# A change to a kernel

A Trainium2 kernel in Tile for eight cores. Each change is traced through the code before it is run; then its result is given, and at the end why.

## The inputs

From the reference program:

~~~python
D_MODEL = 1024
BATCH = 1
SEQ = 2048
DEPTH = 1
CHUNK = 64
Q_BLOCK = 128
N_MIXERS = 3
D_FF = 4 * D_MODEL
EPS = 1e-6
A_HEADS = 8
A_HEAD_DIM = D_MODEL // (2 * A_HEADS)
A_V_DIM = 2 * A_HEAD_DIM
POOL_WINDOWS = (2, 4, 8, 16)
POOL_GROUP = D_MODEL // len(POOL_WINDOWS)
C_HEADS = 8
C_HEAD_DIM = D_MODEL // C_HEADS
C_KV_HEADS = 2
IDX_HEADS = 8
IDX_DIM = 64
TOPK_MAX = 256
C_SPLIT_SIZES = (C_HEADS * C_HEAD_DIM, C_KV_HEADS * C_HEAD_DIM, C_KV_HEADS * C_HEAD_DIM,
                 IDX_HEADS * IDX_DIM, IDX_DIM, IDX_HEADS)
C_IN = sum(C_SPLIT_SIZES)
kernel_name = "hybrid_diffattn_pool_dsa_trunk"
_drawn_inputs = setup_float32
def setup_float32(seed: int = 0) -> dict:
    key = jax.random.key(0)
    ks = jax.random.split(key, 24)
    f32 = jnp.float32
    nA, nB, nC = _n_layers_of(0), _n_layers_of(1), _n_layers_of(2)
    def w(k, shape, fan_in, gain=1.0):
        return jax.random.normal(k, shape, f32) * (gain * fan_in ** -0.5)
    def g(k, shape):
        return 1.0 + 0.02 * jax.random.normal(k, shape, f32)
    def lam(k, shape):
        return 0.1 * jax.random.normal(k, shape, f32)
    return {
        "x": jax.random.normal(ks[0], (BATCH, SEQ, D_MODEL), f32),
        "norm1_g": g(ks[1], (DEPTH, D_MODEL)),
        "norm2_g": g(ks[2], (DEPTH, D_MODEL)),
        "a_w_in": w(ks[3], (nA, D_MODEL, 3 * D_MODEL), D_MODEL),
        "a_q_norm_g": g(ks[4], (nA, A_HEAD_DIM)),
        "a_k_norm_g": g(ks[5], (nA, A_HEAD_DIM)),
        "a_lambda_q1": lam(ks[6], (nA, A_HEAD_DIM)),
        "a_lambda_k1": lam(ks[7], (nA, A_HEAD_DIM)),
        "a_lambda_q2": lam(ks[8], (nA, A_HEAD_DIM)),
        "a_lambda_k2": lam(ks[9], (nA, A_HEAD_DIM)),
        "a_subln_g": g(ks[10], (nA, A_V_DIM)),
        "a_w_out": w(ks[11], (nA, A_HEADS * A_V_DIM, D_MODEL), A_HEADS * A_V_DIM, 0.5),
        "b_w_group": w(ks[12], (nB, len(POOL_WINDOWS), POOL_GROUP, POOL_GROUP), POOL_GROUP),
        "b_scale": g(ks[13], (nB, D_MODEL)),
        "c_w_in": w(ks[14], (nC, D_MODEL, C_IN), D_MODEL),
        "c_q_norm_g": g(ks[15], (nC, C_HEAD_DIM)),
        "c_k_norm_g": g(ks[16], (nC, C_HEAD_DIM)),
        "c_w_out": w(ks[17], (nC, C_HEADS * C_HEAD_DIM, D_MODEL), C_HEADS * C_HEAD_DIM, 0.5),
        "mlp_w1": w(ks[18], (DEPTH, D_MODEL, D_FF), D_MODEL),
        "mlp_w2": w(ks[19], (DEPTH, D_FF, D_MODEL), D_FF, 0.5),
    }
def setup_float32(seed=0):
    import zlib
    import numpy as np
    out = dict(_drawn_inputs(seed))
    spreads = {}
    factors = {'norm1_g': 3.651,
     'norm2_g': 4.854,
     'a_q_norm_g': 7.743,
     'a_k_norm_g': 6.673,
     'a_lambda_q1': 5.427,
     'a_lambda_k2': 8.0,
     'a_subln_g': 6.43}
    for name, (base, spread) in spreads.items():
        noise = np.random.default_rng([zlib.crc32(name.encode()), seed]).standard_normal(out[name].shape)
        drawn = base * np.exp(spread * noise) if base else spread * noise
        out[name] = __import__('jax').numpy.asarray(drawn.astype(out[name].dtype))
    for name, factor in factors.items():
        out[name] = (out[name] * factor).astype(out[name].dtype)
    return out
def setup_inputs():
    return {k: jnp.asarray(v).astype(jnp.bfloat16) for k, v in setup_float32(0).items()}
~~~

## The kernel

This version passes the check below.

~~~python
from contextlib import ExitStack
import concourse.bass as bass
import concourse.tile as tile
from concourse import mybir
from concourse.kernels.custom_comms.mesh import (
    tile_mesh_allgather_device,
    tile_mesh_alltoall_device,
)
from concourse.masks import make_identity
F32 = mybir.dt.float32
BF = mybir.dt.bfloat16
FH = mybir.dt.float16
AF = mybir.ActivationFunctionType
OP = mybir.AluOpType
AX = mybir.AxisListType
GROUPS = [list(range(8))]
EPS = 1e-6
NEG = -1.0e30
OFFLOAD = {}
PBUFS = 24
def input_shard_spec():
    return {}
def kernel(tc, ins, outs):
    nc = tc.nc
    x = ins["x"][0]
    w_in = ins["a_w_in"][0].rearrange("(t p) f -> p t f", p=128)
    w_out = ins["a_w_out"][0].rearrange("(t p) f -> p t f", p=128)
    w1d = ins["mlp_w1"][0].rearrange("(t p) f -> p t f", p=128)
    w2d = ins["mlp_w2"][0].rearrange("(t p) f -> p t f", p=128)
    out = outs[0][0]
    es = ExitStack()
    pid = nc.scalar.partition_id()
    with es, tc.manual_schedule(engines={mybir.EngineType.Pool}):
        cp = es.enter_context(tc.sbuf_pool(name="const", bufs=1))
        wp = es.enter_context(tc.sbuf_pool(name="wts", bufs=1))
        qes = ExitStack()
        qp = qes.enter_context(tc.sbuf_pool(name="qkv", bufs=1))
        nc.scalar.preload_act_table_set("natural_log_exp_and_others")
        xT = qp.tile([128, 8, 2048], BF, name="xT")
        wqt = qp.tile([128, 4, 384], F32, name="raw", bufs=2)
        wq = wqt[:].rearrange("p a b -> p (a b)").bitcast(BF).rearrange("p (t f) -> p t f", f=384)
        ws = qp.tile([128, 8, 384], FH, name="ws")
        g1 = cp.tile([128, 8], BF, name="g1")
        xres = cp.tile([128, 2, 1024], BF, name="xres")
        nc.scalar.dma_start(
            out=xres[:, 0:1, :], in_=x.rearrange("(b q) f -> q b f", b=2)[bass.ds(pid * 128, 128), 0:1, :]
        )
        nc.scalar.dma_start(
            out=xres[:, 1:2, :], in_=x.rearrange("(b q) f -> q b f", b=2)[bass.ds(pid * 128, 128), 1:2, :]
        )
        for j in range(3):
            nc.scalar.dma_start(
                out=wq[:, :, j * 128 : (j + 1) * 128],
                in_=w_in[:, :, bass.ds(pid * 128 + j * 1024, 128)],
            )
        nc.sync.dma_start(out=g1[:], in_=ins["norm1_g"][0].rearrange("(t p) -> p t", p=128))
        mine = cp.tile([128, 2], F32, name="mine")
        allsq = cp.tile([128, 8, 2], F32, name="allsq")
        xsq = qp.tile([128, 2, 1024], BF, name="xsq")
        for p in range(2):
            nc.scalar.activation(
                out=xsq[:, p, :], in_=xres[:, p, :], func=AF.Square, accum_out=mine[:, p : p + 1]
            )
        with tc.collective(replica_groups=GROUPS, shared_outs=[allsq[:]], sems=2) as cc:
            recv_sem, sent_sem = cc.sems
            inc = cc.remote_dma_broadcast_einops(
                allsq[:], mine[:], remote_sem=recv_sem, local_sem=sent_sem, repeat="R p f -> S p R f"
            )
            cc.wait_inc(recv_sem, inc, acquire=[allsq[:]])
            cc.wait_inc(
                sent_sem, nc.gpsimd.remote_dma_broadcast_local_sem_inc, acquire_for_writing=[mine[:]],
                block_collective=True,
            )
        sent = nc.gpsimd.memset(mine[:], 0.0)
        def load_x(a, b):
            d = nc.sync.dma_start_transpose(out=xT[:, :, a:b], in_=x[a:b, :])
            after(sent, d)
            return d
        def after(first, then):
            tc.add_manual_dep(
                then.ins, first.ins.name,
                mybir.DependencyInfo(mybir.DependencyClass.Sync, mybir.DependencyReason.DATA),
                reason="loads in the order of their need",
            )
        load_x(0, 128)
        gq = cp.tile([128, 1], BF, name="gq")
        gk = cp.tile([128, 1], BF, name="gk")
        for half in range(2):
            sl = slice(half * 64, half * 64 + 64)
            nc.gpsimd.dma_start(out=gq[sl, :], in_=ins["a_q_norm_g"].rearrange("o p -> p o"))
            nc.gpsimd.dma_start(out=gk[sl, :], in_=ins["a_k_norm_g"].rearrange("o p -> p o"))
        load_x(128, 256)
        for c in range(1, 8):
            lastx = load_x(c * 256, c * 256 + 256)
        gs = cp.tile([128, 1], BF, name="gs")
        lq = cp.tile([128, 4, 64], BF, name="lq")
        g2 = cp.tile([128, 1024], BF, name="g2")
        nc.gpsimd.dma_start(out=gs[:], in_=ins["a_subln_g"].rearrange("o p -> p o"))
        for j, n in enumerate(("a_lambda_q1", "a_lambda_k1", "a_lambda_q2", "a_lambda_k2")):
            nc.gpsimd.dma_start(out=lq[:, j, :], in_=ins[n][0].partition_broadcast(128))
        def late_loads():
            after(lastx, nc.sync.dma_start(out=g2[:], in_=ins["norm2_g"][0].partition_broadcast(128)))
        ident = cp.tile([128, 128], BF, name="ident")
        make_identity(nc, ident[:])
        identh = cp.tile([128, 128], FH, name="identh")
        nc.vector.tensor_copy(out=identh[:], in_=ident[:])
        ones = cp.tile([128, 1], BF, name="ones")
        nc.vector.memset(ones[:], 1.0)
        maskL = cp.tile([128, 128], BF, name="maskL")
        maskR = cp.tile([128, 128], BF, name="maskR")
        sel = cp.tile([128, 128], BF, name="sel")
        nc.gpsimd.memset(maskL[:], 0.0)
        nc.gpsimd.memset(maskR[:], 0.0)
        nc.gpsimd.memset(sel[:], 0.0)
        for r in (0, 64):
            nc.gpsimd.memset(maskL[r : r + 1, 0:64], 1.0)
            nc.gpsimd.memset(maskR[r : r + 1, 64:128], NEG)
            nc.gpsimd.memset(sel[r : r + 1, :], 1.0)
        epsc = cp.tile([128, 1], F32, name="epsc")
        nc.vector.memset(epsc[:], EPS)
        gqk = cp.tile([128, 1], F32, name="gqk")
        nc.vector.tensor_tensor(out=gqk[:], in0=gq[:], in1=gk[:], op=OP.mult)
        nc.vector.tensor_scalar(out=gqk[:], in0=gqk[:], scalar1=0.125, scalar2=None, op0=OP.mult)
        g1f = cp.tile([128, 8], F32, name="g1f")
        nc.vector.tensor_copy(out=g1f[:], in_=g1[:])
        for t in range(8):
            if t % 8 < 5:
                nc.vector.tensor_scalar(
                    out=ws[:, t, :], in0=wq[:, t, :], scalar1=g1f[:, t : t + 1], scalar2=None, op0=OP.mult
                )
            else:
                nc.scalar.activation(out=ws[:, t, :], in_=wq[:, t, :], func=AF.Copy, scale=g1f[:, t : t + 1])
        gsub = cp.tile([128, 1], F32, name="gsub")
        lprod = cp.tile([128, 2, 64], F32, name="lprod")
        lsum = cp.tile([128, 2], F32, name="lsum")
        lexp = cp.tile([128, 2], F32, name="lexp")
        cvec = cp.tile([128, 2], F32, name="cvec")
        def lambdas():
            nc.vector.tensor_scalar(out=gsub[:], in0=gs[:], scalar1=0.8, scalar2=None, op0=OP.mult)
            lqv = lq[:].rearrange("p (a b) d -> p a b d", b=2)
            nc.vector.tensor_tensor(out=lprod[:], in0=lqv[:, :, 0, :], in1=lqv[:, :, 1, :], op=OP.mult)
            nc.vector.tensor_reduce(out=lsum[:], in_=lprod[:], op=OP.add, axis=AX.X)
            nc.scalar.activation(out=lexp[:], in_=lsum[:], func=AF.Exp)
            nc.vector.memset(cvec[:], 1.0)
            nc.vector.scalar_tensor_tensor(
                out=cvec[:, 1:2], in0=lexp[:, 1:2], scalar=-0.2, in1=lexp[:, 0:1],
                op0=OP.add, op1=OP.subtract,
            )
        aes = ExitStack()
        at = aes.enter_context(tc.sbuf_pool(name="attn1", bufs=1, side="right"))
        psM = es.enter_context(tc.psum_pool(name="psM", bufs=2))
        psS = es.enter_context(tc.psum_pool(name="psS", bufs=2))
        psA = es.enter_context(tc.psum_pool(name="psA", bufs=2))
        qT = at.tile([128, 2048], FH, name="qT")
        kT = at.tile([128, 2048], FH, name="kT")
        vx = at.tile([128, 16, 132], BF, name="vx")
        nc.gpsimd.memset(vx[:, :, 128:129], 1.0)
        raws, ssqs = {}, {}
        rst = cp.tile([128, 4, 16], F32, name="rst")
        def rowstats():
            nc.vector.tensor_scalar(
                out=rst[:, 0, :].rearrange("p (b r) -> p b r", b=2), in0=allsq[:].rearrange("p r b -> p b r"),
                scalar1=1.0 / 1024, scalar2=EPS, op0=OP.mult, op1=OP.add,
            )
            nc.vector.tensor_scalar(out=rst[:, 1, :], in0=rst[:, 0, :], scalar1=EPS, scalar2=None, op0=OP.mult)
            nc.scalar.activation(out=rst[:, 2, :], in_=rst[:, 0, :], func=AF.Ln)
            nc.scalar.activation(out=rst[:, 3, :], in_=rst[:, 2, :], func=AF.Exp, scale=-0.5)
        def project(c):
            raw = raws[c] = qp.tile([128, 4, 384], F32, name="raw", bufs=2)
            ssq = ssqs[c] = qp.tile([128, 4, 4], F32, name="ssq", bufs=2)
            for t in range(4):
                i = c * 4 + t
                ps = psA.tile([128, 512], F32, name="acc")
                for d in range(8):
                    nc.tensor.matmul(
                        ps[:, 0:384], lhsT=xT[:, d, i * 128 : (i + 1) * 128], rhs=ws[:, d, :],
                        start=d == 0, stop=d == 7,
                    )
                nc.scalar.copy(out=raw[:, t, :], in_=ps[:, 0:384])
                sq = qp.tile([128, 256], BF, name="sq", bufs=2)
                nc.scalar.activation(out=sq[:], in_=ps[:, 0:256], func=AF.Square)
                nc.vector.tensor_reduce(
                    out=ssq[:, t, :], in_=sq[:].rearrange("p (a b) -> p a b", b=64), op=OP.add, axis=AX.X
                )
                yield
        def normalize(c):
            raw, ssq = raws[c], ssqs[c]
            st = qp.tile([128, 3, 16], F32, name="st", bufs=2)
            nc.vector.scalar_tensor_tensor(
                out=st[:, 0, :].rearrange("p (a b) -> p a b", b=4), in0=ssq[:], scalar=1.0 / 64,
                in1=rst[:, 1, c * 4 : c * 4 + 4].unsqueeze(2).broadcast_to([128, 4, 4]), op0=OP.mult, op1=OP.add,
            )
            nc.scalar.activation(out=st[:, 1, :], in_=st[:, 0, :], func=AF.Ln)
            nc.scalar.activation(out=st[:, 2, :], in_=st[:, 1, :], func=AF.Exp, scale=-0.5)
            yield
            pq = psA.tile([128, 2, 512], FH, name="acc")
            for t in range(4):
                i = c * 4 + t
                qk = qp.tile([128, 4, 64], FH, name="qk", bufs=2)
                nc.vector.tensor_tensor(
                    out=qk[:], in0=raw[:, t, 0:256].rearrange("p (a b) -> p a b", b=64),
                    in1=st[:, 2, t * 4 : t * 4 + 4].unsqueeze(2).broadcast_to([128, 4, 64]), op=OP.mult,
                )
                qkf = qk[:].rearrange("p a b -> p (a b)")
                nc.tensor.transpose(pq[:, 0, t * 128 : (t + 1) * 128], qkf[:, 0:128], identh[:])
                nc.tensor.transpose(pq[:, 1, t * 128 : (t + 1) * 128], qkf[:, 128:256], identh[:])
            nc.scalar.activation(
                out=qT[:, c * 512 : (c + 1) * 512], in_=pq[:, 0, :], func=AF.Copy, scale=gqk[:]
            )
            nc.scalar.copy(out=kT[:, c * 512 : (c + 1) * 512], in_=pq[:, 1, :])
            for t in range(4):
                nc.gpsimd.tensor_scalar(
                    out=vx[:, c * 4 + t, 0:128], in0=raw[:, t, 256:384], scalar1=rst[:, 3, c * 4 + t : c * 4 + t + 1], scalar2=None,
                    op0=OP.mult,
                )
            yield
        stages = [at.tile([128, 8, 128], BF, name=f"stage{p}") for p in range(2)]
        recv = [cp.tile([128, 8, 128], BF, name=f"recv{p}") for p in range(2)]
        P = {}
        mT = {}
        nqs = [at.tile([128, 4, 128], BF, name=f"nq{b}") for b in range(2)]
        for b in range(2):
            nc.gpsimd.memset(nqs[b][:], 0.0)
        def maxes(g):
            nq = nqs[g % 2]
            for t in range(4):
                i = 4 * g + t
                W = (i + 1) * 128
                nch = (W + 511) // 512
                cm = at.tile([128, 2, 4], F32, name="cm", bufs=2)
                nof = OFFLOAD.get(g, 0)
                if nof:
                    sb = at.tile([128, 2, 2, 512], BF, name="sb", bufs=2)
                for c in range(nch):
                    w = min(512, W - c * 512)
                    ps = [psM.tile([128, 512], F32, name="mx") for m in range(2)]
                    for m in range(2):
                        r = slice(m * 64, m * 64 + 64)
                        nc.tensor.matmul(
                            ps[m][:, 0:w], lhsT=qT[r, i * 128 : (i + 1) * 128], rhs=kT[r, c * 512 : c * 512 + w],
                            start=True, stop=True, skip_group_check=True,
                        )
                    if c == nch - 1:
                        for m in range(2):
                            r = slice(m * 64, m * 64 + 64)
                            nc.tensor.matmul(
                                ps[m][:, w - 128 : w], lhsT=maskL[r, :], rhs=maskR[r, :], start=False, stop=True,
                                skip_group_check=True,
                            )
                    if c < nof:
                        for m in range(2):
                            nc.scalar.copy(out=sb[:, c, m, :], in_=ps[m][:])
                        if c == nof - 1:
                            for k in range(1, nof):
                                nc.vector.tensor_tensor(out=sb[:, 0], in0=sb[:, 0], in1=sb[:, k], op=OP.max)
                            for h in (256, 128):
                                nc.vector.tensor_tensor(
                                    out=sb[:, 0, :, 0:h], in0=sb[:, 0, :, 0:h], in1=sb[:, 0, :, h : 2 * h], op=OP.max
                                )
                    else:
                        for m in range(2):
                            nc.vector.tensor_reduce(
                                out=cm[:, m, c : c + 1], in_=ps[m][:, 0:w], op=OP.max, axis=AX.X
                            )
                    yield
                if nof:
                    nc.vector.tensor_reduce(out=cm[:, :, nof - 1], in_=sb[:, 0, :, 0:128], op=OP.max, axis=AX.X)
                nqv = nq[:, t, :].rearrange("p (a b) -> p a b", b=64)[:, :, 0]
                nc.vector.tensor_reduce(out=nqv, in_=cm[:, :, max(0, nof - 1) : nch], op=OP.max, axis=AX.X, negate=True)
            pm = psA.tile([128, 4, 128], BF, name="acc")
            for t in range(4):
                nc.tensor.transpose(pm[:, t, :], nq[:, t, :], ident[:])
            mT[g] = at.tile([128, 4, 128], BF, name="mT", bufs=2)
            nc.scalar.copy(out=mT[g][:], in_=pm[:])
            yield
        def scores(g):
            mr = mT[g][:].rearrange("p a b -> p (a b)")
            for j in range(4 * g + 4):
                off = max(0, j - 4 * g) * 128
                ps = psS.tile([128, 2, 512], F32, name="s")
                for m in range(2):
                    r = slice(m * 64, m * 64 + 64)
                    nc.tensor.matmul(
                        ps[:, m, off:512], lhsT=kT[r, j * 128 : (j + 1) * 128],
                        rhs=qT[r, g * 512 + off : (g + 1) * 512],
                        start=True, stop=False, skip_group_check=True,
                    )
                for m in range(2):
                    r = slice(m * 64, m * 64 + 64)
                    nc.tensor.matmul(
                        ps[:, m, off:512], lhsT=sel[r, :], rhs=mr[r, off:512],
                        start=False, stop=True, skip_group_check=True,
                    )
                if j >= 4 * g:
                    for m in range(2):
                        r = slice(m * 64, m * 64 + 64)
                        nc.tensor.matmul(
                            ps[:, m, off : off + 128], lhsT=maskR[r, :], rhs=maskL[r, :],
                            start=False, stop=True, skip_group_check=True,
                        )
                pt = at.tile([128, 2, 512], BF, name="P", bufs=PBUFS)
                nc.scalar.activation(out=pt[:, :, off:512], in_=ps[:, :, off:512], func=AF.Exp)
                P[g, j] = pt
                yield
        def values(g):
            o = at.tile([128, 4, 128], F32, name="o", bufs=2)
            for t in range(4):
                i = 4 * g + t
                po = psA.tile([128, 512], F32, name="acc")
                for m in range(2):
                    for j in range(i + 1):
                        nc.tensor.matmul(
                            po[:, m * 132 : m * 132 + 129], lhsT=P[g, j][:, m, t * 128 : (t + 1) * 128],
                            rhs=vx[:, j, 0:129], start=j == 0, stop=j == i,
                        )
                    if m == 0:
                        yield
                pv = po[:, 0:264].rearrange("p (a b) -> p a b", b=132)
                rl = at.tile([128, 2], F32, name="rl", bufs=2)
                nc.vector.reciprocal(out=rl[:], in_=pv[:, :, 128])
                o1 = at.tile([128, 128], F32, name="o1", bufs=2)
                nc.vector.tensor_scalar(
                    out=o1[:], in0=pv[:, 1, 0:128], scalar1=rl[:, 1:2], scalar2=cvec[:, 1:2],
                    op0=OP.mult, op1=OP.mult,
                )
                nc.vector.scalar_tensor_tensor(
                    out=o[:, t, :], in0=pv[:, 0, 0:128], scalar=rl[:, 0:1], in1=o1[:], op0=OP.mult, op1=OP.add
                )
                yield
            osq = at.tile([128, 4, 128], F32, name="osq", bufs=1)
            nc.gpsimd.tensor_tensor(out=osq[:], in0=o[:], in1=o[:], op=OP.mult)
            ost = at.tile([128, 3, 4], F32, name="ost", bufs=2)
            nc.vector.tensor_reduce(out=ost[:, 0, :], in_=osq[:], op=OP.add, axis=AX.X)
            nc.scalar.activation(out=ost[:, 1, :], in_=ost[:, 0, :], func=AF.Ln, scale=1.0 / 128, bias=epsc[:])
            nc.scalar.activation(out=ost[:, 2, :], in_=ost[:, 1, :], func=AF.Exp, scale=-0.5)
            on = at.tile([128, 4, 128], BF, name="on", bufs=2)
            nc.gpsimd.tensor_tensor(
                out=on[:], in0=o[:], in1=ost[:, 2, :].unsqueeze(2).broadcast_to([128, 4, 128]), op=OP.mult
            )
            yield
            pot = psA.tile([128, 4, 128], BF, name="acc")
            for t in range(4):
                nc.tensor.transpose(pot[:, t, :], on[:, t, :], ident[:])
            t0 = g % 2 * 4
            nc.vector.tensor_scalar(
                out=stages[g // 2][:, t0 : t0 + 4, :], in0=pot[:], scalar1=gsub[:], scalar2=None, op0=OP.mult
            )
        wo = wp.tile([128, 8, 1024], BF, name="wo")
        w1 = [wp.tile([128, 8, 2048], BF, name="w1a"), None]
        chain = []
        late_loads()
        def load(out, in_):
            d = nc.sync.dma_start(out=out, in_=in_)
            after(chain[-2] if len(chain) >= 2 else lastx, d)
            chain.append(d)
        for j in range(4):
            load(wo[:, j * 2 : j * 2 + 2, :], w_out[:, j * 2 : j * 2 + 2, :])
        for j in range(8):
            load(w1[0][:, j, :], w1d[:, j, 0:2048])
        def a2a(p):
            tile_mesh_alltoall_device(tc, recv[p][:], stages[p][:], replica_groups=GROUPS)
        def seq(*parts):
            for q in parts:
                if callable(q):
                    q()
                else:
                    yield from q
        def together(*lanes):
            lanes = [[g, n, 0] for g, n in lanes]
            while lanes:
                lane = min(lanes, key=lambda q: q[2] / q[1])
                lane[2] += 1
                if next(lane[0], StopIteration) is StopIteration:
                    lanes.remove(lane)
        rowstats()
        together((project(0), 4))
        together((project(1), 4), (normalize(0), 2))
        together((seq(normalize(1), project(2)), 6), (maxes(0), 5))
        together((seq(normalize(2), project(3)), 6), (maxes(1), 9), (scores(0), 4))
        together((maxes(2), 13), (scores(1), 8), (seq(normalize(3), lambdas, values(0)), 12))
        qes.close()
        wp2 = es.enter_context(tc.sbuf_pool(name="wts2", bufs=1, reuse_waits="tile"))
        w1[1] = wp2.tile([128, 8, 2048], BF, name="w1b")
        for j in range(8):
            load(w1[1][:, j, :], w1d[:, j, 2048:4096])
        uT = [wp2.tile([128, 8, 128], BF, name=f"uT{p}") for p in range(2)]
        hs = [wp2.tile([128, 1024], F32, name=f"hs{p}") for p in range(2)]
        def outproj(p):
            h = hs[p]
            for c in range(2):
                py = psA.tile([128, 512], F32, name="acc")
                for t in range(8):
                    nc.tensor.matmul(
                        py[:], lhsT=recv[p][:, t, :], rhs=wo[:, t, c * 512 : (c + 1) * 512],
                        start=t == 0, stop=t == 7,
                    )
                nc.vector.tensor_tensor(
                    out=h[:, c * 512 : (c + 1) * 512], in0=py[:], in1=xres[:, p, c * 512 : (c + 1) * 512], op=OP.add
                )
            u = wp2.tile([128, 1024], BF, name="u", bufs=2)
            hst = wp2.tile([128, 4], F32, name="hst", bufs=2)
            nc.scalar.activation(out=u[:], in_=h[:], func=AF.Square, accum_out=hst[:, 0:1])
            nc.scalar.activation(out=hst[:, 1:2], in_=hst[:, 0:1], func=AF.Ln, scale=1.0 / 1024, bias=epsc[:])
            nc.scalar.activation(out=hst[:, 2:3], in_=hst[:, 1:2], func=AF.Exp, scale=-0.5)
            nc.vector.scalar_tensor_tensor(
                out=u[:], in0=h[:], scalar=hst[:, 2:3], in1=g2[:], op0=OP.mult, op1=OP.mult
            )
            return u
        def transpose_u(p, u):
            pu = psA.tile([128, 8, 128], BF, name="acc")
            for t in range(8):
                nc.tensor.transpose(pu[:, t, :], u[:, t * 128 : (t + 1) * 128], ident[:])
            nc.vector.tensor_copy(out=uT[p][:], in_=pu[:])
        def mlp1(p):
            hT = (wp2 if p == 0 else mp).tile([128, 32, 128], BF, name=f"hT{p}")
            for f in range(4):
                ph = psS.tile([128, 2, 512], F32, name="s")
                phv = ph[:].rearrange("p a (b c) -> p (a b) c", c=128)
                for j in range(8):
                    ff = f * 8 + j
                    for t in range(8):
                        nc.tensor.matmul(
                            phv[:, j, :], lhsT=w1[ff // 16][:, t, ff % 16 * 128 : (ff % 16 + 1) * 128],
                            rhs=uT[p][:, t, :], start=t == 0, stop=t == 7,
                        )
                rl2 = wp2.tile([128, 8, 128], BF, name="rl2", bufs=2)
                nc.scalar.activation(out=rl2[:], in_=phv, func=AF.Relu)
                nc.vector.tensor_tensor(out=hT[:, f * 8 : f * 8 + 8, :], in0=rl2[:], in1=rl2[:], op=OP.mult)
            return hT
        def mlp2(p, hT):
            for c in range(2):
                py = psA.tile([128, 512], F32, name="acc")
                for ff in range(32):
                    nc.tensor.matmul(
                        py[:], lhsT=hT[:, ff, :], rhs=w2[ff // 16][:, ff % 16, c * 512 : (c + 1) * 512],
                        start=ff == 0, stop=ff == 31,
                    )
                ot = mp.tile([128, 512], BF, name="ot", bufs=2)
                nc.vector.tensor_tensor(out=ot[:], in0=py[:], in1=hs[p][:, c * 512 : (c + 1) * 512], op=OP.add)
                every = mp.tile([128, 8, 512], BF, name="every", bufs=1)
                tile_mesh_allgather_device(
                    tc, every[:], ot[:], "R p f -> S p R f", replica_groups=GROUPS
                )
                nc.sync.dma_start(
                    out=out[p * 1024 : (p + 1) * 1024, c * 512 : (c + 1) * 512].rearrange(
                        "(r p) f -> p r f", p=128
                    ),
                    in_=every[:],
                )
        together((maxes(3), 17), (scores(2), 12), (seq(values(1), lambda: a2a(0)), 10))
        together((scores(3), 16), (values(2), 10))
        u0 = outproj(0)
        together((values(3), 10))
        transpose_u(0, u0)
        a2a(1)
        hT0 = mlp1(0)
        aes.close()
        mp = es.enter_context(tc.sbuf_pool(name="mlp", bufs=1, side="right", reuse_waits="tile"))
        w2 = [mp.tile([128, 16, 1024], BF, name=f"w2{k}") for k in range(2)]
        for j in range(16):
            load(w2[j // 8][:, j % 8 * 2 : j % 8 * 2 + 2, :], w2d[:, j * 2 : j * 2 + 2, :])
        transpose_u(1, outproj(1))
        hT1 = mlp1(1)
        mlp2(0, hT0)
        mlp2(1, hT1)
~~~

## The check

Each version is built for the chip and then run in the instruction-level simulator with its race detector on. The run must end, and the outputs must be finite and agree with the reference within bounds. A version can fail by a data race, a semaphore race, a deadlock, NaN or inf, wrong values, a read of memory that it has not written, or a refusal by the build. The simulator fills memory that was never written with NaN and refuses most reads of bytes that still belong to an earlier tile. Tile gives a tile its slot at its first write; tiles of one tag take their slots in the order in which the code first writes them, while other ready work may be reordered; a deadlock over slots is found when the kernel is built.

## Change 1, to the kernel above

~~~diff
--- before.py
+++ after.py
@@ -30,7 +30,7 @@
     out = outs[0][0]
     es = ExitStack()
     pid = nc.scalar.partition_id()
-    with es, tc.manual_schedule(engines={mybir.EngineType.Pool}):
+    with es, tc.manual_schedule(engines={mybir.EngineType.Pool, mybir.EngineType.PE}):
         cp = es.enter_context(tc.sbuf_pool(name="const", bufs=1))
         wp = es.enter_context(tc.sbuf_pool(name="wts", bufs=1))
         qes = ExitStack()
@@ -176,6 +176,8 @@
                         ps[:, 0:384], lhsT=xT[:, d, i * 128 : (i + 1) * 128], rhs=ws[:, d, :],
                         start=d == 0, stop=d == 7,
                     )
+                    if d in (1, 3, 5):
+                        yield
                 nc.scalar.copy(out=raw[:, t, :], in_=ps[:, 0:384])
                 sq = qp.tile([128, 256], BF, name="sq", bufs=2)
                 nc.scalar.activation(out=sq[:], in_=ps[:, 0:256], func=AF.Square)
@@ -304,6 +306,7 @@
                 yield
         def values(g):
             o = at.tile([128, 4, 128], F32, name="o", bufs=2)
+            ost = at.tile([128, 3, 4], F32, name="ost", bufs=2)
             for t in range(4):
                 i = 4 * g + t
                 po = psA.tile([128, 512], F32, name="acc")
@@ -326,15 +329,20 @@
                 nc.vector.scalar_tensor_tensor(
                     out=o[:, t, :], in0=pv[:, 0, 0:128], scalar=rl[:, 0:1], in1=o1[:], op0=OP.mult, op1=OP.add
                 )
+                if g == 3:
+                    nc.vector.scalar_tensor_tensor(
+                        out=o1[:], in0=o[:, t, :], scalar=1.0, in1=o[:, t, :], op0=OP.mult, op1=OP.mult,
+                        accum_out=ost[:, 0, t : t + 1],
+                    )
                 yield
-            osq = at.tile([128, 4, 128], F32, name="osq", bufs=1)
-            nc.gpsimd.tensor_tensor(out=osq[:], in0=o[:], in1=o[:], op=OP.mult)
-            ost = at.tile([128, 3, 4], F32, name="ost", bufs=2)
-            nc.vector.tensor_reduce(out=ost[:, 0, :], in_=osq[:], op=OP.add, axis=AX.X)
+            if g < 3:
+                osq = at.tile([128, 4, 128], F32, name="osq", bufs=1)
+                nc.gpsimd.tensor_tensor(out=osq[:], in0=o[:], in1=o[:], op=OP.mult)
+                nc.vector.tensor_reduce(out=ost[:, 0, :], in_=osq[:], op=OP.add, axis=AX.X)
             nc.scalar.activation(out=ost[:, 1, :], in_=ost[:, 0, :], func=AF.Ln, scale=1.0 / 128, bias=epsc[:])
             nc.scalar.activation(out=ost[:, 2, :], in_=ost[:, 1, :], func=AF.Exp, scale=-0.5)
             on = at.tile([128, 4, 128], BF, name="on", bufs=2)
-            nc.gpsimd.tensor_tensor(
+            (nc.gpsimd if g < 3 else nc.vector).tensor_tensor(
                 out=on[:], in0=o[:], in1=ost[:, 2, :].unsqueeze(2).broadcast_to([128, 4, 128]), op=OP.mult
             )
             yield
@@ -365,6 +373,11 @@
                     q()
                 else:
                     yield from q
+        def some(gen, n):
+            for _ in range(n):
+                if next(gen, StopIteration) is StopIteration:
+                    return
+                yield
         def together(*lanes):
             lanes = [[g, n, 0] for g, n in lanes]
             while lanes:
@@ -373,11 +386,12 @@
                 if next(lane[0], StopIteration) is StopIteration:
                     lanes.remove(lane)
         rowstats()
-        together((project(0), 4))
-        together((project(1), 4), (normalize(0), 2))
-        together((seq(normalize(1), project(2)), 6), (maxes(0), 5))
-        together((seq(normalize(2), project(3)), 6), (maxes(1), 9), (scores(0), 4))
-        together((maxes(2), 13), (scores(1), 8), (seq(normalize(3), lambdas, values(0)), 12))
+        together((project(0), 16))
+        together((project(1), 16), (normalize(0), 2))
+        p2 = project(2)
+        together((seq(normalize(1), lambdas, some(p2, 7)), 9), (maxes(0), 5))
+        together((seq(p2, normalize(2)), 11), (maxes(1), 9), (scores(0), 4))
+        together((maxes(2), 13), (scores(1), 8), (seq(project(3), normalize(3)), 18), (values(0), 10))
         qes.close()
         wp2 = es.enter_context(tc.sbuf_pool(name="wts2", bufs=1, reuse_waits="tile"))
         w1[1] = wp2.tile([128, 8, 2048], BF, name="w1b")
~~~

### Trace

1. The diff, in order.
 - `manual_schedule(engines={Pool, PE})`: PE's instructions are now issued in written order.
 - `project`: a `yield` after d = 1, 3, 5, so a `psA` tile (tag `acc`, 2 slots) stays open across steps.
 - `values`: `ost` tile call moved up; for g == 3 a DVE `scalar_tensor_tensor` with `accum_out=ost[:, 0, t]`, output `o1`.
 - `values`: `osq` and the reduce only for g < 3; `on` on VectorE for g == 3.
 - `some(gen, n)`: new helper.
 - Lanes rearranged: `project(2)` split 7 + 9, `lambdas` moved up, `normalize(2)` and `project(3)` moved later.

2. Step counts. `project` yields at d = 1, 3, 5 and at the end of each t: 4 x 4 = 16, matching the 16 in the calls. `normalize` yields 2. `values` yields 2 per t (8), once after `on`, then ends: 9 yields and a tenth call, matching 10. `maxes(2)`: i = 8..11 give W = 1152, 1280, 1408, 1536, nch = 3 each, so 12 + 1 = 13. `seq(normalize(1), lambdas, some(p2, 7))` is 2 + 7 = 9. `seq(p2, normalize(2))` is 9 + 2 = 11. `seq(project(3), normalize(3))` is 18. No work is dropped: a lane is removed only on StopIteration.

3. Can in-order PE deadlock over `acc`? Three tiles open in the written order with two slots would do it: the third's first matmul would wait for a release that needs later PE work. Tiles that stay open over a yield are `ps` in `project` and `po` in `values` (between m = 0 and m = 1). `pq`, `pm` and `pot` are opened, filled and read within one step.
 - `project(1)` with `normalize(0)`: one open `ps` plus `pq` is two.
 - Third call: after seven steps `p2` has finished t = 0 and stands at t = 1, d = 5 with `ps` open. `pm` of `maxes(0)` is the second. `normalize(1)` precedes `p2` in its lane.
 - Fourth call: the open `ps` carries over; `pm` of `maxes(1)` is the second, and `pq` of `normalize(2)` follows `p2`'s end.
 - Fifth call: `ps` of `project(3)` and `po` of `values(0)` can both be open. Would `pm` of `maxes(2)` then be a third? It is opened on call 13, chosen at ratio 12/13 = 0.923. By then `project(3)`'s lane has made every call with k/18 < 0.923, k = 0..16: 17 calls, and call 16 closed the last `ps`. `values(0)` has made all 10. Nothing is open.

4. With two open, does a new `acc` tile need the particular slot of the older open one? While one `ps` spans four calls, `po` for t and then t + 1 may come. Slots are allocated from a free pool, so the second `po` takes the slot that the first `po` released after its DVE readers, which wait only on earlier PE work. The deadlock question closes there.

5. Does PE order meet the P slots (24)? `scores(0)` to `scores(2)` take 4 + 8 + 12 = 24. `scores(3)` needs 16: 4 from group 0, 8 from group 1, 4 from group 2. Group 2's tiles are last read on call 8 of `values(2)` (t = 3, m = 1). The score step j = 12 is chosen at 12/16 = 0.75; `values(2)` has by then made calls k = 0..7, eight of them. The release precedes it in PE order. `s` holds two tiles, whose exps need only those slots.

6. Other cross-engine cycles. `outproj(0)` on PE waits for `recv[0]`, whose exchange needs `stages[0]` from `values(0)` and `values(1)`; both precede it. `pot` of `values(2)` waits for a Pool `on` that follows `a2a(0)` on Pool, and that exchange needs no later PE work. `mlp1(0)` stands after `transpose_u(0, u0)`. `transpose_u(1, outproj(1))` follows `a2a(1)`. `mlp2` waits for `w2`, which waits for the attention pool's tiles, all used earlier. No edge runs backward.

7. Producers against consumers in the new lane order. `maxes(1)` and `scores(0)` need normalizations 0 and 1, written by the third call. `maxes(2)` needs `normalize(2)`, fourth call. `maxes(3)` and `scores(3)` need `normalize(3)`, fifth call. `values(0)` needs `P[0, 0..3]`, fourth call, `cvec` from `lambdas` in the third, and `vx` 0..3. `mT[0]` exists before `scores(0)`'s first step. `lambdas` reads `gs` and `lq`, loaded well above.

8. Tag `raw`, two slots: the weights, raw0, raw1, raw2, raw3. raw2 starts after `normalize(0)`; raw3 starts after `normalize(1)`, the reader of raw1. `ssq` and `st` turn the same way. `qes.close()` still follows `normalize(3)`.

9. Do paused groups disturb PSUM? The Trainium skill's PSUM page states that a starting matmul clears bits over its own 2 KiB bank and written quadrants, nothing else. `ps` of 384 fp32 is alone in its bank; psM 2 + psS 4 + psA 2 = 8 banks, one per `acc`. In `po`, m = 1 starts after m = 0 stopped, and a clear leaves data. The pause at d = 1, 3 or 5 is harmless.

10. The g == 3 square. Inputs are `o[:, t, :]` twice, SBUF, same start quadrant, so the VectorE hang condition for differing quadrants does not apply. Output `o1` was the previous instruction's `in1`. The Trainium skill's VectorE page warns that one engine's program order alone does not make a read-after-write safe; `o` is written by the immediately preceding DVE instruction, and Tile tracks that dependency and emits the wait. `o1` is not read afterwards.

11. Does `ost` get fully written? t = 0..3 writes columns 0..3 of row 0 as [128, 1] fp32 before `Ln` reads the row; rows 1 and 2 are written by ScalarE. The remaining question is which operation the accumulator applies: a sum gives the same quantity as the removed reduce, while a product would be wrong. The printed lines do not show the VectorE accumulator's operation when `op1` is mult, and the Trainium skill does not settle it for this instruction. This stays the residual risk.

12. `on` on VectorE for g == 3: fp32 inputs in SBUF, a broadcast in1, bf16 output, the shapes used on Pool. `ost`, `o` and `on` have two slots; `on(1)` was transposed earlier. `osq` is absent for g == 3 and nothing reads it there. SBUF does not grow.

13. Forecast. The riskiest new access is the paused `acc` tile under in-order PE; at most two stay open, and `pm` of `maxes(2)` comes after `project(3)` and `values(0)` closed theirs. The unproved item is the accumulator's operation, a wrong-value risk of modest weight. No certain fault was found, so a pass is expected.

Verdict before the run: it passes the check (chance of passing: 80 in 100).

### Result

The version passed the check.

## Why change 1 passed

A near version read memory that it had not written, or went out of bounds:

~~~text
concourse.bass_interp.WorkerFailure: Worker process crashed during simulation: 1 (exit code 1), 2 (exit code 1), 3 (exit code 1), 4 (exit code 1), 5 (exit code 1), 6 (exit code 1), 7 (exit code 1), 8 (exit code 1)
Worker 1 raised RuntimeError: Attempt to read data for sbuf tensor cvec_194 (id: 32) accessed memory that's uninitialized
(The other workers' errors are in this exception's `raised`, and on stderr.)
~~~

From that version to this one:

~~~diff
--- before.py
+++ after.py
@@ -390,7 +390,7 @@
         together((project(1), 16), (normalize(0), 2))
         p2 = project(2)
-        together((seq(normalize(1), some(p2, 7)), 9), (maxes(0), 5))
+        together((seq(normalize(1), lambdas, some(p2, 7)), 9), (maxes(0), 5))
         together((seq(p2, normalize(2)), 11), (maxes(1), 9), (scores(0), 4))
-        together((maxes(2), 13), (scores(1), 8), (seq(project(3), normalize(3), lambdas), 18), (values(0), 10))
+        together((maxes(2), 13), (scores(1), 8), (seq(project(3), normalize(3)), 18), (values(0), 10))
         qes.close()
         wp2 = es.enter_context(tc.sbuf_pool(name="wts2", bufs=1, reuse_waits="tile"))
~~~

The place most easily broken is `lambdas`, the only writer of `cvec` and `gsub`. Its first reader is the second call of `values(0)`, through `scalar2=cvec[:, 1:2]`. The change gives `values(0)` a lane of its own in the fifth `together`, so no sequence inside that lane puts `lambdas` first, as `seq(normalize(3), lambdas, values(0))` did in the kernel before.

The line that keeps it right is `seq(normalize(1), lambdas, some(p2, 7))`. `normalize(1)` yields twice, so `lambdas` is emitted on that lane's third call, two `together` calls before `values(0)` begins.

The near version had `seq(project(3), normalize(3), lambdas)` beside `values(0)`. That lane yields 16 + 2 = 18 times and reaches `lambdas` on call 19, at ratio 18/18. `values(0)` makes its last call at 9/10. Every read of `cvec` in `values(0)` was thus written before its write, and Tile follows written order. The message names `cvec_194` as uninitialized, which pins it. The deciding rule, that the write must be written before the read, comes from the code and the message.

The PE order also holds: no third `acc` tile is opened while two are unfinished.

The trace in hindsight. Step 7 holds the deciding fact: "`cvec` from `lambdas` in the third". Step 13 ranks the paused `acc` tile as riskiest instead.

Step 3 is false at "`pm` of `maxes(1)` is the second". That `pm` comes at ratio 8/9; the lane of 11 has then made calls k = 0..9, ten of them, and `p2`'s last nine steps are over, so no `ps` is open. The conclusion stands.

Step 4 rests partly on how the scheduler picks a free slot; the build found no deadlock. Step 11's doubt, whether `accum_out` sums, is settled for the simulator by the pass; on the chip it is not run.

To carry over. When a change moves a consumer out of a sequence into its own interleaved lane, find the call that emits each shared constant's writer and check that it comes before the first reader's call.
